# A change to a kernel

A Trainium2 kernel in Tile for eight cores. Each change is traced through the code before it is run; then its result is given, and at the end why.

## The inputs

From the reference program:

~~~python
D_MODEL = 2048
BATCH = 1
SEQ = 1024
DEPTH = 1
N_MIXERS = 4
MIX_WIDTH = D_MODEL
RMS_EPS = 1e-6
NEG_INF = -1e30
S5_GROUP = 16
S5_GROUPS = MIX_WIDTH // S5_GROUP
S5_STATE = 64
S5_DT_MIN = 1e-3
S5_DT_MAX = 1e-1
DIFF_HEADS = 16
DIFF_HEAD_DIM = MIX_WIDTH // (2 * DIFF_HEADS)
Q_BLOCK = 128
MOBA_HEADS = 16
MOBA_HEAD_DIM = MIX_WIDTH // MOBA_HEADS
MOBA_BLOCK = 256
MOBA_TOPK = 3
MOBA_Q_CHUNK = 16
SWA_Q_HEADS = 32
SWA_KV_HEADS = 4
SWA_HEAD_DIM = MIX_WIDTH // SWA_Q_HEADS
SWA_WINDOW = 128
kernel_name = 'hybrid_s5_diff_moba_swa_trunk'
_drawn_inputs = setup_float32
def setup_float32(seed: int = 0) -> dict:
    key = jax.random.key(0)
    ks = jax.random.split(key, 32)
    f32 = jnp.float32
    d, e = D_MODEL, MIX_WIDTH
    n_a, n_b, n_c, n_d = (_n_layers_of(0), _n_layers_of(1), _n_layers_of(2), _n_layers_of(3))
    g, p, c = S5_GROUPS, S5_STATE, S5_GROUP
    def nrm(k, shape, scale):
        return jax.random.normal(k, shape, f32) * scale
    swa_cols = SWA_Q_HEADS * SWA_HEAD_DIM + 2 * SWA_KV_HEADS * SWA_HEAD_DIM + e
    n_idx = jnp.arange(p, dtype=f32)
    return {
        'x': nrm(ks[0], (BATCH, SEQ, d), 1.0),
        'pre_norm': 1.0 + nrm(ks[1], (DEPTH, d), 0.02),
        'post_norm': 1.0 + nrm(ks[2], (DEPTH, d), 0.02),
        's5_w_in': nrm(ks[3], (n_a, d, 2 * e), d ** -0.5),
        's5_a_re': -0.5 + nrm(ks[4], (n_a, g, p), 0.01),
        's5_a_im': math.pi * n_idx + nrm(ks[5], (n_a, g, p), 0.01),
        's5_log_dt': jax.random.uniform(ks[6], (n_a, g), f32, math.log(S5_DT_MIN), math.log(S5_DT_MAX)),
        's5_b_re': nrm(ks[7], (n_a, g, p, c), (2 * c) ** -0.5),
        's5_b_im': nrm(ks[8], (n_a, g, p, c), (2 * c) ** -0.5),
        's5_c_re': nrm(ks[9], (n_a, g, c, p), 0.5),
        's5_c_im': nrm(ks[10], (n_a, g, c, p), 0.5),
        's5_d': nrm(ks[11], (n_a, e), 1.0),
        's5_w_glu': nrm(ks[12], (n_a, e, e), e ** -0.5),
        's5_b_glu': nrm(ks[13], (n_a, e), 0.01),
        's5_w_out': nrm(ks[14], (n_a, e, d), e ** -0.5),
        'diff_w_in': nrm(ks[15], (n_b, d, 4 * e), d ** -0.5),
        'diff_lq1': nrm(ks[16], (n_b, DIFF_HEAD_DIM), 0.1),
        'diff_lk1': nrm(ks[17], (n_b, DIFF_HEAD_DIM), 0.1),
        'diff_lq2': nrm(ks[18], (n_b, DIFF_HEAD_DIM), 0.1),
        'diff_lk2': nrm(ks[19], (n_b, DIFF_HEAD_DIM), 0.1),
        'diff_subln': 1.0 + nrm(ks[20], (n_b, 2 * DIFF_HEAD_DIM), 0.02),
        'diff_w_out': nrm(ks[21], (n_b, e, d), e ** -0.5),
        'moba_w_in': nrm(ks[22], (n_c, d, 4 * e), d ** -0.5),
        'moba_w_out': nrm(ks[23], (n_c, e, d), e ** -0.5),
        'swa_w_in': nrm(ks[24], (n_d, d, swa_cols), d ** -0.5),
        'swa_sinks': nrm(ks[25], (n_d, SWA_Q_HEADS), 0.5),
        'swa_w_out': nrm(ks[26], (n_d, e, d), e ** -0.5),
    }
def setup_float32(seed=0):
    import zlib
    import numpy as np
    out = dict(_drawn_inputs(seed))
    spreads = {}
    factors = {'post_norm': 3.904, 's5_a_re': 8.0, 's5_b_glu': 8.0}
    for name, (base, spread) in spreads.items():
        noise = np.random.default_rng([zlib.crc32(name.encode()), seed]).standard_normal(out[name].shape)
        drawn = base * np.exp(spread * noise) if base else spread * noise
        out[name] = jnp.asarray(drawn.astype(out[name].dtype))
    for name, factor in factors.items():
        out[name] = (out[name] * factor).astype(out[name].dtype)
    return out
def setup_inputs():
    return {k: jnp.asarray(v).astype(jnp.bfloat16) for k, v in setup_float32(0).items()}
~~~

## The kernel

This version passes the check below.

~~~python
import math
import ml_dtypes
import numpy as np
from concourse import bass, mybir
from concourse.libnrt import PhysicalAddress, get_dma_mask_from_physical, logical_to_physical_core_id
AF = mybir.ActivationFunctionType
OP = mybir.AluOpType
BF = mybir.dt.bfloat16
F32 = mybir.dt.float32
CORES = ("core_a", "core_b", "hbm")
GROUPS = [list(range(8))]
P = 128
EPS = 1e-6
MAGIC = 12582912.0
TWO_PI = 6.283185
N_LO = -7
PW = 129
PIECES = (1, 1, 2, 2, 2, 2, 2, 2, 2)
def input_shard_spec():
    return {
        "s5_a_re": (None, CORES, None),
        "s5_a_im": (None, CORES, None),
        "s5_log_dt": (None, CORES),
        "s5_b_re": (None, CORES, None, None),
        "s5_b_im": (None, CORES, None, None),
        "s5_c_re": (None, CORES, None, None),
        "s5_c_im": (None, CORES, None, None),
        "s5_d": (None, CORES),
        "s5_b_glu": (None, CORES),
        "post_norm": (None, CORES),
        "s5_w_glu": (None, None, CORES),
        "s5_w_out": (None, None, CORES),
    }
def _consts():
    i = np.arange(P)
    mask = (i[None, :] // 16 >= i[:, None] // 16).astype(np.float32)
    swap = np.zeros((P, P))
    swap[i, (i + 64) % P] = 1.0
    cb = np.concatenate([mask, swap], axis=1).astype(ml_dtypes.bfloat16)
    sg = np.where(i < 64, 1.0, -1.0)[:, None]
    cf = np.concatenate(
        [
            np.tile(np.arange(N_LO, N_LO + 16), (P, 1)),
            sg,
            -sg,
            TWO_PI * sg,
            np.full((P, 1), math.pi / 2),
            np.full((P, 1), EPS),
            np.full((P, 1), -0.5),
        ],
        axis=1,
    ).astype(np.float32)
    return np.eye(P).astype(ml_dtypes.bfloat16), cb, cf
def kernel(tc, ins, outs):
    nc = tc.nc
    with (
        tc.sbuf_pool(name="big", bufs=1) as big,
        tc.sbuf_pool(name="sm", bufs=1) as sm,
        tc.psum_pool(name="psum", bufs=1) as psum,
        tc.manual_schedule(),
    ):
        _body(tc, nc, ins, outs, big, sm, psum)
def _body(tc, nc, ins, outs, big, sm, psum):
    V, S, G, T, SY = nc.vector, nc.scalar, nc.gpsimd, nc.tensor, nc.sync
    def at(off, shape, dt, name):
        return big.tile(shape, dt, name=name, offset=off)
    def K(shape, dt, name, bufs=1):
        return sm.tile(shape, dt, name=name, tag=name, bufs=bufs)
    def ps(tag, bufs=1, dt=F32):
        return psum.tile([P, 512 if dt == F32 else 1024], dt, name=tag, tag=tag, bufs=bufs)
    def tt(out, a, b, op, eng=V):
        eng.tensor_tensor(out=out, in0=a, in1=b, op=op)
    def ts(out, a, s1, o0, s2=None, o1=OP.bypass, eng=V):
        if s2 is None:
            eng.tensor_scalar(out=out, in0=a, scalar1=s1, scalar2=None, op0=o0)
        else:
            eng.tensor_scalar(out=out, in0=a, scalar1=s1, scalar2=s2, op0=o0, op1=o1)
    def bc_in(ap, n):
        return ap.unsqueeze(2).to_broadcast([P, ap.shape[1], n])
    def bc_out(ap, n):
        return ap.unsqueeze(1).to_broadcast([P, n, ap.shape[1]])
    pid = SY.partition_id()
    id_np, cb_np, cf_np = _consts()
    id_d = nc.inline_tensor(id_np, name="id")
    cb_d = nc.inline_tensor(cb_np, name="cb")
    cf_d = nc.inline_tensor(cf_np, name="cf")
    w_u = at(0, [P, 16, 256], BF, "w_u")
    w_z = at(8192, [P, 16, 256], BF, "w_z")
    w_g = at(16384, [P, 16, 256], BF, "w_g")
    gT = at(24576, [P, 2, 1024], BF, "gT")
    sz = at(28672, [P, 2, 1024], BF, "sz")
    GA = 32768
    aw = at(GA, [P, 16, 128], F32, "aw")
    ar = at(GA + 8192, [P, 16, 128], F32, "ar")
    prod1 = at(GA + 16384, [P, 16, 128], BF, "prod1")
    prod2 = at(GA + 20480, [P, 16, 128], BF, "prod2")
    BtT = at(GA + 24576, [P, 16, 128], BF, "BtT")
    dD = at(GA + 28672, [P, 16, 128], BF, "dD")
    HA = 65536
    h_all, off = [], HA
    for i, n in enumerate(PIECES):
        w = n * 128 + (2 if i == len(PIECES) - 1 else 0)
        h_all.append(at(off, [P, 8, w], BF, f"h_all{i}"))
        off += 16 * w
    where = [(i, j) for i, n in enumerate(PIECES) for j in range(n)]
    SS = 99328
    x_own = at(SS, [P, 2048], BF, "x_own")
    h_mine = at(SS + 4096, [P, 2050], BF, "h_mine")
    UT = at(SS + 8256, [P, 16, 128], BF, "UT")
    COS = at(SS + 12352, [P, 16, 128], BF, "COS")
    SIN = at(SS + 16448, [P, 16, 128], BF, "SIN")
    ON = at(SS + 20544, [P, 16, 128], BF, "ON")
    O2 = at(SS + 24640, [P, 16, 128], BF, "O2")
    M0 = at(SS + 28736, [P, 16, 128], BF, "M0")
    Bt = [at(SS + 32832 + 3072 * q, [P, 8, 192], BF, f"Bt{q}") for q in range(2)]
    rhoT = at(SS + 38976, [P, 16, 128], F32, "rhoT")
    SW = SS + 47168
    XR = 157056
    xo = XR + 16384
    names = ("wP", "rP", "eP", "sP", "cP", "Pr", "Pi", "BB1", "BB2", "bt1", "bt2")
    wP, rP, eP, sP, cP, Pr, Pi, BB1, BB2, bt1, bt2 = (
        at(xo + 1024 * i, [P, 16, 16], BF if n.startswith("BB") else F32, n) for i, n in enumerate(names)
    )
    BC = at(xo + 11264, [P, 512], BF, "BC")
    C1 = at(xo + 12288, [P, 16, 16], BF, "C1")
    C2 = at(xo + 12800, [P, 16, 16], BF, "C2")
    Er = at(XR, [P, 16, 15, 16], BF, "Er")
    Ei = at(XR + 7680, [P, 16, 15, 16], BF, "Ei")
    BCn = at(GA + 16384, [16, 2, 64, 16], BF, "BCn")
    CC = at(xo + 14336, [P, 2, 128], BF, "CC")
    idt = K([P, 128], BF, "idt")
    cb = K([P, 256], BF, "cb")
    cf = K([P, 22], F32, "cf")
    kiot = K([P, 128], F32, "kiot")
    onest = K([P, 128], BF, "onest")
    ident, kio, ones = idt[:], kiot[:], onest[:]
    mask, swap = (cb[:, 128 * j : 128 * j + 128] for j in range(2))
    nvec = cf[:, 0:16]
    sg, nsg, tpisg, halfpi, epsc, mhalf = (cf[:, 16 + j : 17 + j] for j in range(6))
    prmr = K([16, 5, 128], BF, "prmr")
    prm = K([P, 80], F32, "prm")
    dtb = K([P, 16], BF, "dtb")
    gain_o = K([P, 256], BF, "gain_o")
    zero = K([P, 512], BF, "zero")
    V.memset(zero[:], 0.0)
    V.memset(onest[:], 1.0)
    S.dma_start(out=idt[:], in_=id_d[:])
    S.dma_start(out=prmr[:, 2], in_=ins["pre_norm"][0].rearrange("(k p) -> k p", p=P))
    for h, nm in enumerate(("s5_b_re", "s5_b_im")):
        S.dma_start(out=BCn[:, h], in_=ins[nm][0])
    S.dma_start(
        out=prmr[:, 3].rearrange("g (t c) -> g t c", t=8),
        in_=ins["s5_d"][0].rearrange("(g c) -> g c", c=16).unsqueeze(1).to_broadcast([16, 8, 16]),
    )
    S.dma_start(out=prmr[0:2, 4], in_=ins["s5_b_glu"][0].rearrange("(h p) -> h p", p=P))
    for j, nm in enumerate(("s5_a_re", "s5_a_im")):
        G.dma_start(
            out=prmr[:, j].rearrange("g (h p) -> g h p", h=2),
            in_=ins[nm][0].unsqueeze(1).to_broadcast([16, 2, 64]),
        )
    G.dma_start(out=dtb[:], in_=ins["s5_log_dt"][0:1, :].to_broadcast([P, 16]))
    G.iota(kiot[:], pattern=[[1, 128]], base=0, channel_multiplier=0, allow_small_or_imprecise_dtypes=True)
    xk = ins["x"][0].rearrange("(k t) d -> k t d", t=8)
    def load_own(lo, hi):
        SY.dma_start(
            out=x_own[:, lo:hi], in_=xk[:, bass.ds(pid, 1), lo:hi].rearrange("k o d -> k (o d)")
        )
    load_own(0, 256)
    load_own(256, 1024)
    wiv = ins["s5_w_in"][0].rearrange("(k p) n -> p k n", p=P)
    UQ = (0, 4, 6, 8, 11, 16)
    def load_u(q):
        k0, k1 = UQ[q], UQ[q + 1]
        SY.dma_start(out=w_u[:, k0:k1], in_=wiv[:, k0:k1, bass.ds(pid * 256, 256)])
    load_u(0)
    SY.dma_start(out=cf[:], in_=cf_d[:])
    def small(name, n=16):
        return K([P, n], F32, name)
    rho, v8, rA = small("rho"), small("v8"), small("rA", 8)
    lrdt, lrc, v, vr, tmp, mag1 = (small(n) for n in ("lrdt", "lrc", "v", "vr", "tmp", "mag1"))
    den, f1, f2, rden = (small(n) for n in ("den", "f1", "f2", "rden"))
    def square(hh):
        S.activation(
            gT[:, hh], x_own[:, 1024 * hh : 1024 * hh + 1024], AF.Square, accum_out=ssq[:, hh : hh + 1]
        )
    def prep_exponents():
        tt(lrdt[:], lr, dt[:], OP.mult)
        tt(v[:], li, dt[:], OP.mult)
        ts(lrc[:], lrdt[:], -10.0, OP.max)
        ts(v[:], v[:], 1.0 / (2 * math.pi), OP.mult)
        tt(eP[:], bc_in(lrc[:], 16), bc_out(nvec, 16), OP.mult)
        S.activation(eP[:], eP[:], AF.Exp)
        S.activation(mag1[:], lrdt[:], AF.Exp)
        S.activation(rho[:], lrc[:], AF.Exp, scale=8.0)
        square(0)
        ts(tmp[:], v[:], MAGIC, OP.add, MAGIC, OP.subtract)
        tt(den[:], lr, lr, OP.mult)
        tt(vr[:], v[:], tmp[:], OP.subtract)
        tt(f1[:], li, li, OP.mult)
        tt(wP[:], bc_in(vr[:], 16), bc_out(nvec, 16), OP.mult)
        ts(v8[:], vr[:], 8.0, OP.mult)
        ts(rP[:], wP[:], MAGIC, OP.add, MAGIC, OP.subtract)
        ts(tmp[:], v8[:], MAGIC, OP.add, MAGIC, OP.subtract)
        tt(rP[:], wP[:], rP[:], OP.subtract)
        S.activation(sP[:], rP[:], AF.Sin, scale=TWO_PI)
        S.activation(cP[:], rP[:], AF.Abs)
        S.activation(cP[:], cP[:], AF.Sin, scale=-TWO_PI, bias=halfpi)
        square(1)
        tt(v8[:], v8[:], tmp[:], OP.subtract)
        tt(den[:], den[:], f1[:], OP.add)
    def prep_powers():
        for lo, hi in ((-N_LO, 8 - N_LO), (0, -N_LO)):
            for src, dst in ((Pr, Er), (Pi, Ei)):
                S.activation(dst[:, :, lo:hi], src[:, :, lo:hi].unsqueeze(3).to_broadcast([P, 16, hi - lo, 16]), AF.Copy)
        abr, abi, fr, fi, f3, f4 = (small(n) for n in ("abr", "abi", "fr", "fi", "f3", "f4"))
        tt(abr[:], mag1[:], cP[:, :, 1 - N_LO], OP.mult)
        tt(abi[:], mag1[:], sP[:, :, 1 - N_LO], OP.mult)
        ts(abr[:], abr[:], -1.0, OP.add)
        tt(f2[:], abi[:], li, OP.mult)
        tt(f1[:], abr[:], lr, OP.mult)
        tt(f3[:], abi[:], lr, OP.mult)
        tt(f4[:], abr[:], li, OP.mult)
        tt(fr[:], f1[:], f2[:], OP.add)
        tt(fi[:], f3[:], f4[:], OP.subtract)
        tt(fr[:], fr[:], rden[:], OP.mult)
        tt(fi[:], fi[:], rden[:], OP.mult)
        nsfr, nsfi, nfi = (small(n) for n in ("nsfr", "nsfi", "nfi"))
        ts(nsfr[:], fr[:], nsg, OP.mult)
        ts(nsfi[:], fi[:], nsg, OP.mult)
        ts(nfi[:], fi[:], -1.0, OP.mult)
        return fr, nsfr, nsfi, nfi
    def wrap(g):
        ts(ar[:, g : g + 8], aw[:, g : g + 8], MAGIC, OP.add, MAGIC, OP.subtract)
    def prep_rot():
        G.tensor_copy(rhoT[:], bc_in(rho[:], 128))
        G.memset(rhoT[:, :, 127:128], 0.0)
        tt(dD[:], bc_out(ident, 16), bc_in(dcol, 128), OP.mult, G)
        S.activation(aw[:], ar[:], AF.Abs)
        S.activation(COS[:], aw[:], AF.Sin, scale=-TWO_PI, bias=halfpi)
        S.activation(SIN[:], ar[:], AF.Sin, scale=tpisg)
    def prep_b(c0, c1):
        for c in range(c0, c1):
            T.transpose(pb[:, 16 * c : 16 * c + 16], BCn[:, :, :, c].rearrange("g h p -> g (h p)"), ident[0:16, 0:16])
    def prep_c(pt):
        for hh in range(2):
            T.transpose(pt[:, 256 + 128 * hh : 384 + 128 * hh], CC[:, hh, :], ident)
    def copy_c():
        pt = ps("tr", 2, BF)
        prep_c(pt)
        V.tensor_copy(BC[:, 256:512], pt[:, 256:512])
    def copy_b(pt):
        V.tensor_copy(
            BC[:, 0:256].rearrange("p (g c) -> p g c", g=16), pt[:, 0:256].rearrange("p (c g) -> p g c", c=16)
        )
    def prep_bb(fr, nsfr, nsfi, nfi):
        pt = ps("tr", 2)
        T.matmul(pt[:], lhsT=swap, rhs=BC[:], start=True, stop=True)
        g3 = lambda a: a.rearrange("p (g c) -> p g c", g=16)
        B1, B2 = g3(BC[:, 0:256]), g3(pt[:, 0:256])
        tt(bt1[:], bc_in(fr[:], 16), B1, OP.mult)
        tt(bt2[:], bc_in(nsfi[:], 16), B2, OP.mult)
        tt(BB1[:], bt1[:], bt2[:], OP.add)
        tt(bt1[:], bc_in(nfi[:], 16), B1, OP.mult)
        tt(bt2[:], bc_in(nsfr[:], 16), B2, OP.mult)
        tt(BB2[:], bt1[:], bt2[:], OP.add)
        ts(C1[:], g3(BC[:, 256:512]), sg, OP.mult)
        ts(C2[:], g3(pt[:, 256:512]), -1.0, OP.mult)
    def table(out, c1, c2, n0, step, add=True):
        i0 = n0 - N_LO
        sl = slice(i0, i0 + 8) if step > 0 else slice(i0, i0 - 8 if i0 - 8 >= 0 else None, -1)
        v4 = [p_[:].rearrange("p g (t c) -> p g t c", t=8) for p_ in (prod1, prod2)]
        for o_, e_, c_ in ((v4[0], Er, c1), (v4[1], Ei, c2)):
            tt(o_, e_[:, :, sl], c_[:].unsqueeze(2).to_broadcast([P, 16, 8, 16]), OP.mult)
        if add:
            tt(out[:], prod1[:], prod2[:], OP.add)
    def prep_bt(q):
        pt = ps("tr", 2, BF)
        for j in range(8):
            T.transpose(pt[:, 128 * j : 128 * j + 128], BtT[:, 8 * q + j], ident)
        ptv = pt[:].rearrange("p (g s) -> p g s", g=8)
        S.activation(Bt[q][:, :, 64:192], ptv, AF.Copy)
        S.activation(Bt[q][:, :, 0:64], ptv[:, :, 64:128], AF.Copy)
    warm = ps("sc0")
    for n in [512] * 6 + [256]:
        T.matmul(warm[:, 0:n], lhsT=zero[:, 0:128], rhs=zero[:, 0:n], start=True, stop=True)
    jk = K([P, 1], F32, "jk")
    S.activation(jk[:], zero[:, 0:1], AF.Exp)
    pp = ps("acc2", 1, BF)
    pb = ps("sc1", 1, BF)
    gain_f = K([P, 16], F32, "gain_f")
    T.transpose(pp[:, 0:16], prmr[0:16, 2], ident[0:16, 0:16])
    V.tensor_copy(gain_f[:], pp[:, 0:16])
    lr, li, _, dcol = (prm[:, 16 * j : 16 * j + 16] for j in range(4))
    ssq = K([P, 2], F32, "ssq")
    ms = K([P, 1], F32, "ms")
    rst = K([P, 1], F32, "rst")
    dt = K([P, 16], F32, "dt")
    S.activation(dt[:], dtb[:], AF.Exp)
    bglh = K([P, 2], F32, "bglh")
    jg = K([P, 1], F32, "jg")
    xt = {}
    ppar = ps("sc0", 1, BF)
    def load_parameters(js, pt):
        for j, n in js:
            T.transpose(pt[:, 16 * j : 16 * j + n], prmr[0:n, j], ident[0:n, 0:n])
    def late_parameters():
        pt = ps("tr", 2, BF)
        load_parameters(((3, 16), (4, 2)), pt)
        V.tensor_copy(prm[:, 48:66], pt[:, 48:66])
        ts(bglh[:], prm[:, 64:66], 0.5, OP.mult, eng=G)
    def x_t(first, n, tag):
        xt[first] = ps(tag, 2 if tag == "tr" else 1, BF)
        for j in range(n):
            T.transpose(
                xt[first][:, 128 * j : 128 * j + 128], x_own[:, 128 * (first + j) : 128 * (first + j) + 128], ident
            )
    x_t(0, 1, "acc0")
    x_t(1, 1, "acc1")
    warm2 = ps("acc3")
    T.matmul(warm2[:, 0:480], lhsT=zero[:, 0:128], rhs=zero[:, 0:480], start=True, stop=True)
    prep_b(0, 5)
    x_t(2, 2, "acc2")
    x_t(4, 4, "tr")
    load_parameters(((0, 16), (1, 16)), ppar)
    prep_b(5, 16)
    def h_act(first, n):
        for j in (2, 3, 0, 1):
            k = first + j
            S.activation(
                h_mine[:, 128 * k : 128 * k + 128], xt[first][:, 128 * j : 128 * j + 128], AF.Copy,
                scale=gain_f[:, k : k + 1],
            )
    def h_dve(first, n):
        V.tensor_tensor(
            out=h_mine[:, 128 * first : 128 * (first + n)].rearrange("p (k c) -> p k c", k=n),
            in0=xt[first][:, 0 : 128 * n].rearrange("p (k c) -> p k c", k=n),
            in1=bc_in(gain_f[:, first : first + n], 128), op=OP.mult,
        )
    r_bc = K([P, 8, 128], BF, "r_bc")
    dR = K([P, 128], BF, "dR")
    r_own = K([P, 128], BF, "r_own")
    with tc.collective(
        replica_groups=GROUPS, shared_outs=[*(h[:] for h in h_all), r_bc[:]], sems=len(PIECES) + 1
    ) as cc:
        def share_r():
            pt = ps("sc0")
            T.matmul(pt[:, 0:128], lhsT=ones, rhs=dR[:], start=True, stop=True)
            V.tensor_copy(r_own[:], pt[:, 0:128])
            cc.remote_dma_broadcast_einops(
                r_bc[:], r_own[:], remote_sem=cc.sems[len(PIECES)], repeat="R p f -> S p R f"
            )
            cc.wait_inc(cc.sems[len(PIECES)], 16, acquire=[r_bc[:]])
        def send_h(i):
            k = sum(PIECES[:i])
            last = i == len(PIECES) - 1
            cc.remote_dma_broadcast_einops(
                h_all[i][:], h_mine[:, 128 * k : 128 * (k + PIECES[i]) + (2 if last else 0)],
                remote_sem=cc.sems[i], repeat="R p f -> S p R f",
            )
        h_dve(0, 1)
        send_h(0)
        h_dve(1, 1)
        send_h(1)
        h_dve(2, 2)
        send_h(2)
        V.memset(w_u[:, UQ[1], 0:1], 0.0)
        load_u(1)
        V.memset(x_own[:, 1024:1025], 0.0)
        load_own(1024, 2048)
        h_act(4, 4)
        V.tensor_copy(prm[:, 0:32], ppar[:, 0:32])
        up = [ps(f"acc{i}") for i in range(4)]
        hooks = {}
        def u_mm(k0, k1):
            for k in range(k0, k1):
                i, j = where[k]
                for t in range(8):
                    T.matmul(
                        up[t // 2][:, 256 * (t % 2) : 256 * (t % 2) + 256],
                        lhsT=h_all[i][:, t, 128 * j : 128 * j + 128],
                        rhs=w_u[:, k], start=(k == 0 and t % 2 == 0), stop=(k == 15),
                        skip_group_check=True,
                    )
                    if (k, t) in hooks:
                        hooks[k, t]()
        for i in range(3):
            cc.wait_inc(cc.sems[i], 16, acquire=[h_all[i][:]])
        u_mm(0, 4)
        x_t(8, 4, "tr")
        x_t(12, 4, "tr")
        prep_exponents()
        G.tensor_copy(jg[:], vr[:, 0:1])
        send_h(3)
        G.memset(w_u[:, UQ[2], 0:1], 0.0)
        load_u(2)
        G.tensor_copy(jg[:], den[:, 0:1])
        send_h(4)
        G.memset(w_u[:, UQ[3], 0:1], 0.0)
        load_u(3)
        SY.dma_start(out=cb[:], in_=cb_d[:])
        for lo, nm in ((0, "s5_c_re"), (64, "s5_c_im")):
            SY.dma_start(out=CC[:, :, lo : lo + 64], in_=ins[nm][0].rearrange("(h g) c p -> (g c) h p", h=2))
        copy_b(pb)
        V.reciprocal(rden[:], den[:])
        tt(aw[:, 0:8], bc_in(v8[:, 0:8], 128), bc_out(kio, 8), OP.mult, G)
        tt(aw[:, 8:16], bc_in(v8[:, 8:16], 128), bc_out(kio, 8), OP.mult, G)
        wrap(0)
        h_dve(8, 4)
        V.memset(w_u[:, UQ[4], 0:1], 0.0)
        load_u(4)
        send_h(5)
        send_h(6)
        tt(Pr[:], eP[:], cP[:], OP.mult)
        tt(Pi[:], eP[:], sP[:], OP.mult)
        tt(ms[:], ssq[:, 0:1], ssq[:, 1:2], OP.add)
        ts(ms[:], ms[:], 1.0 / 2048, OP.mult, EPS, OP.add)
        G.tensor_tensor(out=rst[:], in0=ms[:], in1=mhalf, op=OP.pow)
        h_dve(12, 4)
        send_h(7)
        wrap(8)
        V.tensor_copy(h_mine[:, 2048:2049], rst[:])
        tt(h_mine[:, 2049:2050], rst[:], h_mine[:, 2048:2049], OP.subtract)
        ts(dR[:], ident, rst[:], OP.mult)
        send_h(8)
        tt(ar[:, 0:8], aw[:, 0:8], ar[:, 0:8], OP.subtract, G)
        fs = prep_powers()
        G.memset(w_z[:, 0, 0:1], 0.0)
        tt(ar[:, 8:16], aw[:, 8:16], ar[:, 8:16], OP.subtract, G)
        for i in range(3, len(PIECES)):
            cc.wait_inc(cc.sems[i], 16, acquire=[h_all[i][:]])
        hooks[8, 0] = lambda: (copy_c(), late_parameters())
        hooks[8, 3] = share_r
        hooks[9, 2] = lambda: (prep_rot(), prep_bb(*fs), table(BtT, BB1, BB2, 7, -1), table(ON, C1, C2, -7, 1, False))
        hooks[14, 7] = lambda: prep_bt(0)
        u_mm(4, 16)
    for q in range(2):
        SY.dma_start(
            out=w_z[:, 8 * q : 8 * q + 8], in_=wiv[:, 8 * q : 8 * q + 8, bass.ds(pid * 256 + 2048, 256)]
        )
    wgv = ins["s5_w_glu"][0].rearrange("(k p) n -> p k n", p=P)
    for q in range(2):
        SY.dma_start(out=w_g[:, 8 * q : 8 * q + 8], in_=wgv[:, 8 * q : 8 * q + 8])
    SY.dma_start(out=gain_o[:], in_=ins["post_norm"][0:1, :].to_broadcast([P, 256]))
    w_o = at(0, [P, 16, 256], BF, "w_o")
    wov = ins["s5_w_out"][0].rearrange("(k p) n -> p k n", p=P)
    for q in range(2):
        SY.dma_start(out=w_o[:, 8 * q : 8 * q + 8], in_=wov[:, 8 * q : 8 * q + 8])
    pz = []
    def zmm():
        for i in range(4):
            ct, th = i // 2, i % 2
            pz.append(ps(("sc0", "acc0", "acc1", "sc1")[i]))
            for k in range(16):
                pi_, j = where[k]
                T.matmul(
                    pz[i][:], lhsT=w_z[:, k, 128 * ct : 128 * ct + 128],
                    rhs=h_all[pi_][:, 4 * th : 4 * th + 4, 128 * j : 128 * j + 128],
                    start=(k == 0), stop=(k == 15),
                )
                yield
    zg = zmm()
    def zf(n):
        for _ in range(n):
            next(zg, None)
    Ub = at(SS, [P, 16, 8, 16], BF, "Ub")
    hl = h_all[-1]
    HR = 128 * PIECES[-1]
    tt(rA[:], hl[:, :, HR], hl[:, :, HR + 1], OP.add)
    for t in range(8):
        src = up[t // 2][:, 256 * (t % 2) : 256 * (t % 2) + 256].rearrange("p (g c) -> p g c", g=16)
        if t in (6, 7):
            S.activation(Ub[:, :, t], src, AF.Copy, scale=rA[:, t : t + 1])
        else:
            ts(Ub[:, :, t], src, rA[:, t : t + 1], OP.mult)
    tt(ON[:], prod1[:], prod2[:], OP.add)
    for lo in (0, 64):
        SY.dma_start(out=O2[lo : lo + 64], in_=ON[64 - lo : 128 - lo])
    xres = [None] * 8
    def load_x(t, gated=False):
        xres[t] = at(XR + 4096 * t, [P, 2048], BF, f"xres{t}")
        if gated:
            G.memset(xres[t][:, 0:1], 0.0)
        SY.dma_start(out=xres[t][:], in_=xk[:, t])
    for t in range(6):
        load_x(t)
    def v3(a):
        return a.rearrange("p (g c) -> p g c", g=4)
    SA, SB, Qs, V1, V2 = (
        [at(SW + 1056 * (2 * i + b), [P, 514], BF, f"{n}{b}") for b in range(2)]
        for i, n in enumerate(("SA", "SB", "Qs", "V1", "V2"))
    )
    for b in range(2):
        V.memset(Qs[b][:, 0:1], 0.0)
    pys = {}
    def ut(q):
        pt = ps("tr", 2, BF)
        for j in range(8):
            T.transpose(pt[:, 128 * j : 128 * j + 128], Ub[:, 8 * q + j].rearrange("p t c -> p (t c)"), ident)
        V.tensor_copy(UT[:, 8 * q : 8 * q + 8], pt[:].rearrange("p (g c) -> p g c", g=8))
    def s_mm(q):
        for dst, lo, tag in ((SA, 64, "acc2"), (SB, 0, "acc3")):
            pa = ps(tag)
            for j in range(4):
                g = 4 * q + j
                T.matmul(
                    pa[:, 128 * j : 128 * j + 128], lhsT=Bt[g // 8][:, g % 8, lo : lo + 128], rhs=UT[:, g], start=True, stop=True
                )
            S.activation(dst[q % 2][:, 0:512], pa[:], AF.Copy)
    def m0_mm(q):
        gs = slice(4 * q, 4 * q + 4)
        pt = ps(("acc1", "sc1")[q % 2])
        for j in range(4):
            T.matmul(
                pt[:, 128 * j : 128 * j + 128], lhsT=BtT[:, 4 * q + j], rhs=ON[:, 4 * q + j],
                start=True, stop=True,
            )
        tt(M0[:, gs], v3(pt[:]), bc_out(mask, 4), OP.mult)
        tt(M0[:, gs], M0[:, gs], dD[:, gs], OP.add, G)
    def chain(q):
        gs = slice(4 * q, 4 * q + 4)
        b = q % 2
        t1, t2, qs = SA[b], SB[b], Qs[b]
        tt(v3(t1[:, 0:512]), v3(t1[:, 0:512]), COS[:, gs], OP.mult)
        tt(v3(t2[:, 0:512]), v3(t2[:, 0:512]), SIN[:, gs], OP.mult)
        tt(t1[:, 0:512], t1[:, 0:512], t2[:, 0:512], OP.add)
        V.tensor_tensor_scan(
            out=qs[:, 1:513], data0=t1[:, 0:512], data1=rhoT[:, gs].rearrange("p g c -> p (g c)"),
            initial=0.0, op0=OP.add, op1=OP.mult,
        )
        tt(v3(V1[b][:, 0:512]), v3(qs[:, 0:512]), COS[:, gs], OP.mult)
        tt(v3(V2[b][:, 0:512]), v3(qs[:, 0:512]), SIN[:, gs], OP.mult, G)
    def y_mm(q):
        b = q % 2
        py = ps("tr", 2)
        for j in range(4):
            g = 4 * q + j
            o = py[:, 128 * j : 128 * j + 128]
            T.matmul(o, lhsT=UT[:, g], rhs=M0[:, g], start=True, stop=False)
            T.matmul(o, lhsT=V1[b][:, 128 * j : 128 * j + 128], rhs=ON[:, g], start=False, stop=False)
            T.matmul(o, lhsT=V2[b][:, 128 * j : 128 * j + 128], rhs=O2[:, g], start=False, stop=True)
        S.activation(
            Yb[:, :, 64 * q : 64 * q + 64].rearrange("p t (g c) -> p g t c", g=4),
            py[:].rearrange("p (g t c) -> p g t c", g=4, t=8),
            AF.Gelu_apprx_tanh,
        )
    def gt_mm(cc, hf):
        pt = ps("tr", 2, BF)
        for t in range(8):
            T.transpose(pt[:, 128 * t : 128 * t + 128], Yb[:, t, 128 * hf : 128 * hf + 128], ident)
        V.tensor_copy(gT[:, hf, 0:512], pt[:, 0:512])
        S.activation(gT[:, hf, 512:1024], pt[:, 512:1024], AF.Copy)
        for th in range(2):
            cc.remote_dma_broadcast_einops(
                g_all[:, hf, th], gT[:, hf, 512 * th : 512 * th + 512],
                remote_sem=cc.sems[2 * hf + th], repeat="R p f -> S p R f",
            )
    zr, tz = {}, {}
    def z_scale(i):
        zr[i] = at(SS + 38976 + 1024 * i, [P, 512], BF, f"zr{i}")
        tt(zr[i][:], pz[i][:], r_bc[:, 4 * (i % 2) : 4 * (i % 2) + 4].rearrange("p t k -> p (t k)"), OP.mult)
    def z_tanh(i):
        tz[i] = at(SS + 43072 + 1024 * i, [P, 512], BF, f"tz{i}")
        S.activation(tz[i][:], zr[i][:], AF.Tanh, scale=0.5)
    def z_gate(i):
        ct, th = i // 2, i % 2
        s_ = sz[:, ct, 512 * th : 512 * th + 512]
        V.scalar_tensor_tensor(out=s_, in0=tz[i][:], scalar=1.0, in1=zr[i][:], op0=OP.add, op1=OP.mult)
        tt(s_, s_, gT[:, ct, 512 * th : 512 * th + 512], OP.mult)
    prep_bt(1)
    zf(14)
    ut(0)
    zf(3)
    ut(1)
    m0_mm(0)
    s_mm(0)
    m0_mm(1)
    zf(2)
    s_mm(1)
    S.activation(jk[:], zero[:, 0:1], AF.Gelu_apprx_tanh)
    chain(0)
    m0_mm(2)
    zf(2)
    m0_mm(3)
    zf(11)
    Yb = at(SS + 4096, [P, 8, 256], BF, "Yb")
    y_mm(0)
    chain(1)
    s_mm(2)
    zf(9)
    y_mm(1)
    zf(2)
    g_all = at(GA, [P, 2, 2, 8, 512], BF, "g_all")
    with tc.collective(replica_groups=GROUPS, shared_outs=[g_all[:]], sems=4) as cc:
        load_x(6, True)
        chain(2)
        s_mm(3)
        zf(3)
        gt_mm(cc, 0)
        chain(3)
        zf(4)
        y_mm(2)
        z_scale(0)
        zf(9)
        y_mm(3)
        S.activation(jk[:], zero[:, 0:1], AF.Tanh)
        zf(3)
        gt_mm(cc, 1)
        load_x(7, True)
        zf(64)
        for i in range(4):
            cc.wait_inc(cc.sems[i], 16, acquire=[g_all[:, i // 2, i % 2]])
    o_all = [at(SS + 32 * PW * t, [P, 8, PW], F32, f"o_all{t}") for t in range(8)]
    for t in range(8):
        G.memset(o_all[t][:].rearrange("p r c -> p (r c)"), 0.0)
    for i in range(1, 4):
        z_scale(i)
    for i in range(4):
        z_tanh(i)
    for i in range(4):
        z_gate(i)
    fts = [at(SS + 37152 + 4096 * b, [P, 2048], BF, f"fts{b}") for b in range(4)]
    sqs = [at(14336 + 512 * b, [P, 256], BF, f"sq{b}") for b in range(2)]
    def o_in(t, a, e):
        return o_all[t][:, a:e, 0:128].bitcast(BF)
    ov = outs[0][0].rearrange("(k t) d -> k t d", t=8)
    YW = (256, 256, 256, 128, 128)
    y2_all = [at(HA + 32 * sum(YW[:i]), [P, 8, 2, w], BF, f"y2_all{i}") for i, w in enumerate(YW)]
    y2 = [at(8192 + 4 * sum(YW[:i]), [P, 2, w], BF, f"y2_{i}") for i, w in enumerate(YW)]
    tgs = [at(12288 + 1024 * b, [P, 2, 256], BF, f"tg{b}") for b in range(2)]
    with tc.collective(replica_groups=GROUPS, shared_outs=[*(y[:] for y in y2_all), *(o[:] for o in o_all)], sems=13) as cc:
        pg = [ps(f"acc{i}") for i in (2, 3, 0, 1)] + [ps("tr", 2)]
        def gate_mm(hf, qt, lo=0, w=256, b=None):
            b = qt if b is None else b
            for ct in range(2):
                for r in range(8):
                    T.matmul(
                        pg[b][:, 256 * ct + lo : 256 * ct + lo + w],
                        lhsT=w_g[:, 2 * r + hf, 128 * ct : 128 * ct + 128],
                        rhs=g_all[:, hf, qt // 2, r, 256 * (qt % 2) + lo : 256 * (qt % 2) + lo + w],
                        start=(hf == 0 and r == 0 and ct == 0), stop=(hf == 1 and r == 7),
                        skip_group_check=True,
                    )
        def gate_out(i, qt, lo=0, w=256):
            tg = tgs[i % 2]
            for ct in range(2):
                c0 = 256 * ct + lo
                S.activation(
                    tg[:, ct, 0:w], pg[i][:, c0 : c0 + w], AF.Tanh, scale=0.5, bias=bglh[:, ct : ct + 1]
                )
            V.scalar_tensor_tensor(
                out=y2[i][:], in0=tg[:, :, 0:w], scalar=1.0,
                in1=sz[:, :, 256 * qt + lo : 256 * qt + lo + w], op0=OP.add, op1=OP.mult,
            )
            cc.remote_dma_broadcast_einops(
                y2_all[i][:], y2[i][:], remote_sem=cc.sems[i], repeat="R p h f -> S p R h f"
            )
        gate_mm(0, 0)
        gate_mm(0, 1)
        for qt in range(3):
            if qt == 2:
                gate_mm(0, qt)
            gate_mm(1, qt)
            gate_out(qt, qt)
        for i, lo in ((3, 0), (4, 128)):
            for hf in range(2):
                gate_mm(hf, 3, lo, 128, i)
            gate_out(i, 3, lo, 128)
        for i in range(5):
            cc.wait_inc(cc.sems[i], 16, acquire=[y2_all[i][:]])
        def out_mm(t):
            po = ps(("sc0", "sc1", "acc2", "acc3")[t % 4])
            yi, lo = (t // 2, 128 * (t % 2)) if t < 6 else (t - 3, 0)
            for r in range(8):
                for ct in range(2):
                    T.matmul(
                        po[:, 0:256],
                        lhsT=y2_all[yi][:, r, ct, lo : lo + 128],
                        rhs=w_o[:, 2 * r + ct],
                        start=(r == 0 and ct == 0), stop=(r == 7 and ct == 1),
                    )
            S.activation(sqs[t % 2][:], po[:, 0:256], AF.Square, scale=0.25, accum_out=o_all[t][:, 0, 128:129])
            V.scalar_tensor_tensor(
                out=o_all[t][:, 0, 0:128].bitcast(BF), in0=po[:, 0:256], scalar=0.25, in1=gain_o[:], op0=OP.mult, op1=OP.mult
            )
        def send(cc, t):
            for arm in tc.SwitchCoreId([mybir.EngineType.Pool], n=256):
                me = arm.logical % 8
                node = arm.node_id_4
                chip = arm.logical - me
                phys = [logical_to_physical_core_id(chip + r, node, trn_type="TRN2") for r in range(8)]
                to = PhysicalAddress.from_phys(phys[0], node_id=node)
                masks = [get_dma_mask_from_physical(ph, phys[0]) for ph in phys]
                if me == 0:
                    cc.wait_inc(
                        cc.sems[5 + t], sum(m.bit_count() for m in masks[1:]), acquire=[o_all[t][:, 1:8]]
                    )
                else:
                    cc.remote_dma(
                        o_all[t][:, me], o_all[t][:, 0], remote_sem=cc.sems[5 + t], pid=to.pnc, routing_id=to.rid,
                        dma_engine_mask=masks[me],
                    )
        rss = {}
        seen = K([P, 1], F32, "seen")
        SPLIT = 6
        def row_sum(t):
            ss = K([P, 1], F32, "ss", 2)
            rss[t] = K([P, 1], F32, "rs", 2)
            jr = K([P, 8], F32, "jr", 2)
            S.activation(jr[:], o_all[t][:, :, 128], AF.Copy, accum_out=ss[:])
            S.activation(rss[t][:], ss[:], AF.Sqrt, scale=1.0 / 2048, bias=epsc)
        def part(t, a, e):
            return fts[t % 4][:, 256 * a : 256 * e]
        def scaled(t, a, e, eng=V):
            out = part(t, a, e).rearrange("p (r c) -> p r c", r=e - a)
            if eng is S:
                S.activation(out, o_in(t, a, e), AF.Copy, scale=rss[t][:])
            else:
                ts(out, o_in(t, a, e), rss[t][:], OP.mult, eng=eng)
        def add(t, a, e, eng=V):
            tt(xres[t][:, 256 * a : 256 * e], part(t, a, e), xres[t][:, 256 * a : 256 * e], OP.add, eng)
        def store(*parts):
            with tc.If(pid == 0):
                for t, a, e in parts:
                    SY.dma_start(out=ov[:, t, 256 * a : 256 * e], in_=xres[t][:, 256 * a : 256 * e])
        for t in range(8):
            out_mm(t)
            send(cc, t)
            if t == 0:
                S.activation(jk[:], epsc, AF.Sqrt)
            if t >= 2:
                scaled(t - 2, SPLIT, 8, S)
                add(t - 2, 6, 8, G)
                add(t - 2, 0, 5)
            if t >= 1:
                row_sum(t - 1)
                V.tensor_copy(seen[:], o_all[t - 1][:, 7, 128:129])
                V.reciprocal(rss[t - 1][:], rss[t - 1][:])
            if t >= 2:
                add(t - 2, 5, 6)
                if t < 7:
                    store((t - 2, 0, 8))
            if t >= 1:
                scaled(t - 1, 0, SPLIT)
        scaled(6, SPLIT, 8, S)
        add(6, 6, 8, G)
        add(6, 0, 4)
        V.tensor_copy(seen[:], o_all[7][:, 7, 128:129])
        add(6, 4, 6)
        row_sum(7)
        V.reciprocal(rss[7][:], rss[7][:])
        scaled(7, 4, 6, S)
        scaled(7, 6, 8, S)
        scaled(7, 0, 4)
        add(7, 0, 4)
        add(7, 4, 6)
        add(7, 6, 8)
        store((5, 0, 5), (5, 5, 8), (6, 0, 4), (6, 4, 8), (7, 0, 4), (7, 4, 8))
~~~

## The check

Each version is built for the chip and then run in the instruction-level simulator with its race detector on. The run must end, and the outputs must be finite and agree with the reference within bounds. A version can fail by a data race, a semaphore race, a deadlock, NaN or inf, wrong values, a read of memory that it has not written, or a refusal by the build. The simulator fills memory that was never written with NaN and refuses most reads of bytes that still belong to an earlier tile. Tile gives a tile its slot at its first write; tiles of one tag take their slots in the order in which the code first writes them, while other ready work may be reordered; a deadlock over slots is found when the kernel is built.

## Change 1, to the kernel above

~~~diff
--- before.py
+++ after.py
@@ -365,8 +365,6 @@
         send_h(2)
         V.memset(w_u[:, UQ[1], 0:1], 0.0)
         load_u(1)
-        V.memset(x_own[:, 1024:1025], 0.0)
-        load_own(1024, 2048)
         h_act(4, 4)
         V.tensor_copy(prm[:, 0:32], ppar[:, 0:32])
         up = [ps(f"acc{i}") for i in range(4)]
@@ -386,20 +384,22 @@
         for i in range(3):
             cc.wait_inc(cc.sems[i], 16, acquire=[h_all[i][:]])
         u_mm(0, 4)
+        cc.wait_inc(cc.sems[3], 16, acquire=[h_all[3][:]])
+        u_mm(4, 5)
         x_t(8, 4, "tr")
         x_t(12, 4, "tr")
+        u_mm(5, 6)
         prep_exponents()
-        G.tensor_copy(jg[:], vr[:, 0:1])
+        G.tensor_copy(jg[:], v[:, 0:1])
         send_h(3)
+        G.memset(x_own[:, 1024:1025], 0.0)
+        load_own(1024, 2048)
         G.memset(w_u[:, UQ[2], 0:1], 0.0)
         load_u(2)
         G.tensor_copy(jg[:], den[:, 0:1])
         send_h(4)
         G.memset(w_u[:, UQ[3], 0:1], 0.0)
         load_u(3)
-        SY.dma_start(out=cb[:], in_=cb_d[:])
-        for lo, nm in ((0, "s5_c_re"), (64, "s5_c_im")):
-            SY.dma_start(out=CC[:, :, lo : lo + 64], in_=ins[nm][0].rearrange("(h g) c p -> (g c) h p", h=2))
         copy_b(pb)
         V.reciprocal(rden[:], den[:])
         tt(aw[:, 0:8], bc_in(v8[:, 0:8], 128), bc_out(kio, 8), OP.mult, G)
@@ -409,6 +409,10 @@
         V.memset(w_u[:, UQ[4], 0:1], 0.0)
         load_u(4)
         send_h(5)
+        G.memset(cb[:, 0:1], 0.0)
+        SY.dma_start(out=cb[:], in_=cb_d[:])
+        for lo, nm in ((0, "s5_c_re"), (64, "s5_c_im")):
+            SY.dma_start(out=CC[:, :, lo : lo + 64], in_=ins[nm][0].rearrange("(h g) c p -> (g c) h p", h=2))
         send_h(6)
         tt(Pr[:], eP[:], cP[:], OP.mult)
         tt(Pi[:], eP[:], sP[:], OP.mult)
@@ -426,13 +430,13 @@
         fs = prep_powers()
         G.memset(w_z[:, 0, 0:1], 0.0)
         tt(ar[:, 8:16], aw[:, 8:16], ar[:, 8:16], OP.subtract, G)
-        for i in range(3, len(PIECES)):
+        for i in range(4, len(PIECES)):
             cc.wait_inc(cc.sems[i], 16, acquire=[h_all[i][:]])
         hooks[8, 0] = lambda: (copy_c(), late_parameters())
         hooks[8, 3] = share_r
         hooks[9, 2] = lambda: (prep_rot(), prep_bb(*fs), table(BtT, BB1, BB2, 7, -1), table(ON, C1, C2, -7, 1, False))
-        hooks[14, 7] = lambda: prep_bt(0)
-        u_mm(4, 16)
+        hooks[15, 3] = lambda: prep_bt(0)
+        u_mm(6, 16)
     for q in range(2):
         SY.dma_start(
             out=w_z[:, 8 * q : 8 * q + 8], in_=wiv[:, 8 * q : 8 * q + 8, bass.ds(pid * 256 + 2048, 256)]
~~~

### Trace

1. Hunks in order.
 - Hunk 1 removes `V.memset(x_own[:, 1024:1025], 0.0)` and `load_own(1024, 2048)` from before `h_act(4, 4)`. It touches x_own columns 1024 to 2047.
 - Hunk 2 adds `cc.wait_inc(cc.sems[3], 16, ...)` and `u_mm(4, 5)` before the two x_t calls, and `u_mm(5, 6)` after them. It changes the jg gate from `vr` to `v`, and puts `G.memset(x_own[:, 1024:1025], 0.0)` and `load_own(1024, 2048)` after `send_h(3)`. It also removes the cb and CC loads.
 - Hunk 3 puts the cb and CC loads between send_h(5) and send_h(6), with `G.memset(cb[:, 0:1], 0.0)` before them.
 - Hunk 4 starts the later waits at 4, moves the prep_bt(0) hook from (14, 7) to (15, 3), and starts the last u_mm at 6.

2. Piece arithmetic. PIECES is (1, 1, 2, 2, 2, ...), so `where` gives k=0 to piece 0, k=1 to piece 1, k=2,3 to piece 2, k=4,5 to piece 3, and k=6,7 to piece 4. u_mm(4, 5) and u_mm(5, 6) read h_all[3] with j=0 and j=1, and the new wait acquires h_all[3]. The loops now cover 0-3, 4, 5 and 6-15, so each k occurs once. `start` is true only at k=0 with even t, and `stop` at k=15, so the accumulation groups in acc0 to acc3 are unaltered. UQ = (0, 4, 6, ...): load_u(1) brings w_u[:, 4:6] and still precedes u_mm(4, 5). The weights for the moved trips are present.

3. Who writes x_own[:, 1024:2048] before its first read? The top of the kernel has `load_own(0, 256)` and `load_own(256, 1024)`. The only other load was `load_own(1024, 2048)`, in hunk 1's place. After the change it stands after send_h(3). The readers, in code order:
 - `x_t(8, 4, "tr")` transposes x_own[:, 128*(8+j) : ...], that is 1024-1151 for j=0 and 1408-1535 for j=3.
 - `x_t(12, 4, "tr")` reads 1536-2047.
 - `prep_exponents()` calls `square(1)`, whose input is `x_own[:, 1024 * hh : 1024 * hh + 1024]` with hh=1, that is 1024-2047.

 All three come in the code before `G.memset(x_own[:, 1024:1025], 0.0)` and the load.

4. Can the dependency tracker turn that round? Edges are taken in the order of tracing: a read traced before a write gives the later write a write-after-read edge. So the memset and the DMA wait for the transposes and for square(1), and the readers wait for no load. `tc.manual_schedule()` also keeps the written order within each engine, though not between engines. x_own lies at SS = 99328, bytes 99328 to 103423, and no printed tile is written there earlier (Ub at SS comes much later). Columns 1024 to 2047 are therefore bytes never written, which the simulator holds as NaN. This is a definite fault on every schedule.

5. Does any engine reach that read, given the new wait? First the placement of the wait. `cc.wait_inc(cc.sems[3], 16, ...)` is written before send_h(3), and sems[3] rises only through send_h(3) on the eight cores. If the wait sits in the same queue that triggers the broadcasts, every core waits before sending and none sends. In `send`, wait_inc and remote_dma both sit in an arm of `tc.SwitchCoreId([mybir.EngineType.Pool], ...)`, and the jg copies on G exist to hold sends back in that queue, so Pool is the likely place for both. The engine of wait_inc outside that switch is not printed. If it is Pool, the cores hang there.

6. Step 5 continued: ScalarE does not depend on that wait.
 - Its order is h_act(4, 4), Exp of eP, mag1, rho, square(0), Sin, Abs, Sin, square(1).
 - The inputs come from VectorE: lrdt, v, lrc, wP, rP. These need prm (copied from ppar, whose transposes were issued before u_mm), dt and cf (loaded by SY near the top).
 - VectorE has h_dve for pieces 0 to 2, the w_u memset, the prm copy, then prep_exponents. None of them needs h_all[3].
 - square(1) writes gT[:, 1], at 24576 and up, with no other user then.

 So ScalarE arrives at square(1) with x_own[:, 1024:2048] unwritten, whether or not Pool and TensorE are stuck. A hang would be declared only once nothing can move, which is after this read.

7. If the wait does not hold send_h(3), x_t(8, 4) also transposes unwritten columns, and h_dve(8, 4) would read them as NaN. Either way the unwritten read comes first.

8. Gate change: `G.tensor_copy(jg[:], v[:, 0:1])`. v is fp32 [P, 16] in SBUF, last written by `ts(v[:], v[:], 1.0 / (2 * math.pi), ...)`, traced earlier. It is a legal Pool operand, and jg is only a sink. Nothing wrong there.

9. cb and CC. The first readers are prep_bb (`swap`), prep_c (CC) at hook (8, 0), and m0_mm (`mask`). All are traced after hunk 3. The Pool memset of cb column 0 precedes the DMA, which overwrites it, and tracking orders the two. CC occupies xo + 14336, clear of C2's end at xo + 13312. These moves hold.

10. Hook (15, 3): BtT is written by table at hook (9, 2), so prep_bt(0) at k=15, t=3 reads it after. Its tr slot reuses one released by the prep_bb or share stage, and prep_bt(1) follows the loop. `s_mm(0)`, which reads Bt[0], is later still. No fault.

11. tr slots: xt[4], xt[8] and xt[12] on two buffers. xt[12] needs xt[4] freed by h_act(4, 4), which ScalarE does without waiting on pieces. No slot cycle arises here.

12. Weighing. The load of x_own's upper half is traced behind all three of its readers, so square(1) reads never-written bytes on any schedule. Possible from the placement of wait_inc is a hang on sems[3], met later by the simulator. NaN in ssq would follow from the same read only if it were let through, and is the alternative naming. The forecast is a failure by a read of unwritten memory.

Verdict before the run: it reads memory that it has not written, or goes out of bounds (chance of passing: 2 in 100).

### Result

The version read memory that it had not written, or went out of bounds.

~~~text
concourse.bass_interp.WorkerFailure: Worker process crashed during simulation: 1 (exit code 1), 2 (exit code 1), 3 (exit code 1), 4 (exit code 1), 5 (exit code 1), 6 (exit code 1), 7 (exit code 1), 8 (exit code 1)
Worker 1 raised RuntimeError: Attempt to read data for sbuf tensor x_own_127 (id: 26) accessed memory that's uninitialized
(The other workers' errors are in this exception's `raised`, and on stderr.)
~~~

## Trying a fix

Steps 3 and 4 found it: worker 1's `x_own_127` (id: 26) is `x_own`, whose columns 1024 to 2047 are read before `load_own(1024, 2048)` is traced. The repair must put that load, still behind `send_h(3)`, before both `x_t` calls and `square(1)`, which therefore leaves `prep_exponents`.

~~~diff
--- before.py
+++ after.py
@@ -206,5 +206,4 @@
         S.activation(cP[:], rP[:], AF.Abs)
         S.activation(cP[:], cP[:], AF.Sin, scale=-TWO_PI, bias=halfpi)
-        square(1)
         tt(v8[:], v8[:], tmp[:], OP.subtract)
         tt(den[:], den[:], f1[:], OP.add)
@@ -385,9 +384,4 @@
             cc.wait_inc(cc.sems[i], 16, acquire=[h_all[i][:]])
         u_mm(0, 4)
-        cc.wait_inc(cc.sems[3], 16, acquire=[h_all[3][:]])
-        u_mm(4, 5)
-        x_t(8, 4, "tr")
-        x_t(12, 4, "tr")
-        u_mm(5, 6)
         prep_exponents()
         G.tensor_copy(jg[:], v[:, 0:1])
@@ -395,4 +389,10 @@
         G.memset(x_own[:, 1024:1025], 0.0)
         load_own(1024, 2048)
+        cc.wait_inc(cc.sems[3], 16, acquire=[h_all[3][:]])
+        u_mm(4, 5)
+        x_t(8, 4, "tr")
+        x_t(12, 4, "tr")
+        square(1)
+        u_mm(5, 6)
         G.memset(w_u[:, UQ[2], 0:1], 0.0)
         load_u(2)
~~~

All readers of the upper half now follow its load. `send_h(3)` needs only `h_act(4, 4)` and the copy of `v`, neither of which waits for `u_mm(4, 5)`, so no cycle appears. ScalarE and TensorE keep their orders, and the send precedes its own declared wait. The remaining risk is a fault hidden by the early stop, such as the moved `cb` load or the slot order at the moved hook; both read as sound. Chance of passing: 88 in 100.

The patched version passed the check.

The run confirms that the load, traced ahead of both `x_t` calls and `square(1)`, closes the unwritten read, and that the patched version has no second fault on the checked path. The patch also moves the `cc.wait_inc` on `cc.sems[3]` behind `send_h(3)`, so the run does not tell whether the old place of that wait was a second fault. The patched version was not run on a chip. It cures the fault and keeps the change: the load stays behind `send_h(3)`, and the matmuls of `k` = 4 and `k` = 5, both in piece 3, stay split round the transposes. The `v` gate and the late `cb` load were checked only together.

## Why change 1 failed

Tile orders accesses as they are traced, so a load traced after its readers waits for them and they wait for no load; here the check then refuses the unwritten bytes that `square(1)` reads. Before the change, the load stood ahead of `h_act(4, 4)`, and so ahead of every reader of the upper half.

A chip would be harmed too (not run): leftover bytes would enter `ssq`.

The trace in hindsight. The forecast was right, by the real cause; steps 3 and 4 decided it.

Step 10 is false: "released by the prep_bb or share stage". `share_r` takes `ps("sc0")`. The `tr` tiles there run `copy_c`, `late_parameters`, `prep_bb`, `prep_bt(0)`; with two slots the last takes the slot of `late_parameters`. Step 6 places `gT[:, 1]` "at 24576 and up": `gT` starts at 24576, but `gT[:, 1]` starts 2048 bytes later, at 26624. Neither slip bears on the forecast.

Step 5's "If it is Pool, the cores hang there", kept as possible in step 12, rested on a guess about unprinted wait placement. By default `cc.wait_inc` executes nothing and holds no engine, so it does not itself block Pool; later accesses to `h_all[3]` wait for the count. `send_h(3)` reads only `h_mine`, but its destination is `h_all[3]`; whether that would make it wait for its own count is not shown, since the first run ended at the read of `x_own`. The patched version declares the wait after `send_h(3)`, so the question does not arise there. It keeps the other moves: the gate on `v`, the late `cb` load and the hook at (15, 3).

To carry over. When a load is moved later in a Tile kernel, list every reader that needs the data it brings, including those inside helper functions such as `square(1)` in `prep_exponents()`, and check that each is traced after the load.
